# A change to a kernel

A Trainium2 kernel in Tile for eight cores. Each change is traced through the code before it is run; then its result is given, and at the end why.

## The inputs

From the reference program:

~~~python
D_MODEL = 2048
BATCH = 1
SEQ = 256
DEPTH = 2
GRID_W = 64
CTX_LEN = 256
N_MIXERS = 2
N_RET_LAYERS = (DEPTH + 1) // 2
N_ATTN_LAYERS = DEPTH // 2
RET_HEADS = 8
RET_DK = D_MODEL // RET_HEADS
RET_DV = 2 * RET_DK
RET_CHUNK = 128
RET_QK_W = RET_HEADS * RET_DK
RET_V_W = RET_HEADS * RET_DV
RET_IN = 2 * RET_QK_W + 2 * RET_V_W
ATTN_HEADS = 16
ATTN_KV_HEADS = 4
ATTN_HEAD_DIM = D_MODEL // ATTN_HEADS
ATTN_GROUP = ATTN_HEADS // ATTN_KV_HEADS
WINDOW = 128
ATTN_BLOCK = 128
ATTN_Q_W = ATTN_HEADS * ATTN_HEAD_DIM
ATTN_KV_W = ATTN_KV_HEADS * ATTN_HEAD_DIM
ATTN_IN = 2 * ATTN_Q_W + 2 * ATTN_KV_W
ROPE_BASE = 10000.0
EPS = 1e-6
NEG_INF = -1e30
kernel_name = 'hybrid_retention_swa_prefix_dit'
_drawn_inputs = setup_float32
def setup_float32(seed: int = 0) -> dict:
    key = jax.random.key(0)
    ks = jax.random.split(key, 20)
    f32 = jnp.float32
    def nrm(k, shape, s):
        return jax.random.normal(k, shape, f32) * s
    e = 5.0 + jnp.arange(RET_HEADS, dtype=f32)
    gamma_logit = jnp.log1p(-jnp.exp2(-e)) + e * math.log(2.0)
    return {
        'x': nrm(ks[0], (BATCH, SEQ, D_MODEL), 1.0),
        'c': nrm(ks[1], (BATCH, D_MODEL), 1.0),
        'ctx': nrm(ks[2], (BATCH, CTX_LEN, D_MODEL), 1.0),
        'c_ctx': nrm(ks[3], (D_MODEL,), 1.0),
        'norm_gain': 1.0 + nrm(ks[4], (DEPTH, D_MODEL), 0.1),
        'ada_w': nrm(ks[5], (DEPTH, D_MODEL, 3 * D_MODEL), 0.5 * D_MODEL ** -0.5),
        'ada_b': nrm(ks[6], (DEPTH, 3 * D_MODEL), 0.01),
        'ret_w_in': nrm(ks[7], (N_RET_LAYERS, D_MODEL, RET_IN), D_MODEL ** -0.5),
        'ret_decay_logit_fwd': gamma_logit[None] + nrm(ks[8], (N_RET_LAYERS, RET_HEADS), 0.1),
        'ret_decay_logit_bwd': gamma_logit[None] + nrm(ks[9], (N_RET_LAYERS, RET_HEADS), 0.1),
        'ret_norm_gain': 1.0 + nrm(ks[10], (N_RET_LAYERS, RET_V_W), 0.1),
        'ret_w_out': nrm(ks[11], (N_RET_LAYERS, RET_V_W, D_MODEL), RET_V_W ** -0.5),
        'attn_w_in': nrm(ks[12], (N_ATTN_LAYERS, D_MODEL, ATTN_IN), D_MODEL ** -0.5),
        'attn_q_gain': 1.0 + nrm(ks[13], (N_ATTN_LAYERS, ATTN_HEAD_DIM), 0.1),
        'attn_k_gain': 1.0 + nrm(ks[14], (N_ATTN_LAYERS, ATTN_HEAD_DIM), 0.1),
        'attn_sink': nrm(ks[15], (N_ATTN_LAYERS, ATTN_HEADS), 0.5),
        'attn_w_out': nrm(ks[16], (N_ATTN_LAYERS, ATTN_Q_W, D_MODEL), ATTN_Q_W ** -0.5),
    }
def setup_float32(seed=0):
    import zlib
    import numpy as np
    out = dict(_drawn_inputs(seed))
    spreads = {}
    factors = {'ada_b': 5.403,
     'ret_norm_gain': 2.837,
     'attn_q_gain': 8.0,
     'attn_k_gain': 8.0,
     'attn_sink': 8.0}
    for name, (base, spread) in spreads.items():
        noise = np.random.default_rng([zlib.crc32(name.encode()), seed]).standard_normal(out[name].shape)
        drawn = base * np.exp(spread * noise) if base else spread * noise
        out[name] = __import__('jax').numpy.asarray(drawn.astype(out[name].dtype))
    for name, factor in factors.items():
        out[name] = (out[name] * factor).astype(out[name].dtype)
    return out
def setup_inputs():
    return {k: jnp.asarray(v).astype(jnp.bfloat16) for k, v in setup_float32(0).items()}
~~~

## The kernel

This version passes the check below. Parts that the changes do not touch are left out, as marked.

~~~python
import numpy as np
import ml_dtypes
import concourse.bass as bass
from concourse import mybir
from contextlib import ExitStack
G = [list(range(8))]
F32 = mybir.dt.float32
BF = mybir.dt.bfloat16
AF = mybir.ActivationFunctionType
ALU = mybir.AluOpType
AX = mybir.AxisListType
EPS = 1e-6
def input_shard_spec():
    m = ("core_a", "core_b", "hbm")
    return {
        "norm_gain": (None, m),
        "ret_decay_logit_fwd": (None, m),
        "ret_decay_logit_bwd": (None, m),
        "ret_norm_gain": (None, m),
        "ret_w_out": (None, m, None),
        "attn_sink": (None, m),
        "attn_w_out": (None, None, m),
    }
# ... lines 24 to 33 left out
    sg0 = np.where(p < 64, -1.0, 1.0)
# ... lines 35 to 38 left out
    sg1 = np.where(p % 64 < 32, -1.0, 1.0)
# ... lines 40 to 43 left out
    it = np.arange(2)
# ... lines 45 to 48 left out
def kernel(tc, ins, outs):
# ... lines 50 to 59 left out
    with es:
        P1 = es.enter_context(tc.sbuf_pool(name="p1", bufs=1))
        PW = es.enter_context(tc.sbuf_pool(name="pw", bufs=1))
        PT = es.enter_context(tc.sbuf_pool(name="pt", bufs=2))
        PS = es.enter_context(tc.psum_pool(name="ps", bufs=1))
        es.enter_context(tc.manual_schedule(engines={mybir.EngineType.PE, mybir.EngineType.SP, mybir.EngineType.Activation, mybir.EngineType.DVE, mybir.EngineType.Pool}))
        def mm_ps(shape=(128, 512), dt=F32):
            return PS.tile(list(shape), dt, name="mm", tag="mm", bufs=6)
        def sm_ps(shape, dt=F32):
            return PS.tile(list(shape), dt, name="sm", tag="sm", bufs=2)
        def hold(dma, on):
            tc.add_manual_dep(
                dma.ins, on.ins.name, mybir.DependencyInfo(mybir.DependencyClass.Sync, mybir.DependencyReason.DATA), reason="issue order"
            )
        xt = [PW.tile([128, 2048], BF, name=f"xt{t}", tag="xt", bufs=4) for t in range(2)]
        def x_load(t):
            nc.sync.dma_start(out=xt[t][:], in_=(ctx, x)[t // 2][0, (t % 2) * 128 : (t % 2 + 1) * 128, :])
# ... lines 77 to 80 left out
        ident = P1.tile([128, 128], BF, name="ident")
        V = P1.tile([36, 128], BF, name="V")
        V2 = P1.tile([6, 128], BF, name="V2")
        AB = P1.tile([2, 6, 128], BF, name="AB")
# ... lines 85 to 92 left out
        lgt = P1.tile([128, 2], BF, name="lgt")
        nc.gpsimd.dma_start(out=lgt[:, 0:1], in_=ins["ret_decay_logit_fwd"][0:1, 0:1].to_broadcast([128, 1]))
        nc.gpsimd.dma_start(out=lgt[:, 1:2], in_=ins["ret_decay_logit_bwd"][0:1, 0:1].to_broadcast([128, 1]))
        sinkb = P1.tile([128, 2], BF, name="sinkb")
        nc.gpsimd.dma_start(out=sinkb[:], in_=ins["attn_sink"][0:1, 0:2].to_broadcast([128, 2]))
        def ada_load(l, w):
            t = PW.tile([128, 16, 256], BF, name="ada", tag="ada", bufs=3)
            src = ada_w[l, :, bass.ds(pid * 256 + w * 2048, 256)].rearrange("(k p) f -> p k f", p=128)
            nc.sync.dma_start(out=t[:, 0:8, :], in_=src[:, 0:8, :])
            nc.sync.dma_start(out=t[:, 8:16, :], in_=src[:, 8:16, :])
            return t
        def w_load(t, src, lo, hi):
            return nc.sync.dma_start(out=t[:, lo:hi, :], in_=src.rearrange("(k p) f -> p k f", p=128)[:, lo:hi, :])
        sc0 = ada_load(0, 1)
        xs = P1.tile([128, 2, 256], BF, name="xs")
# ... lines 108 to 113 left out
        wv = PW.tile([128, 16, 512], BF, name="wv", tag="w16a")
        wg = PW.tile([128, 16, 512], BF, name="wg", tag="w16b")
        wq = PW.tile([128, 16, 256], BF, name="wq", tag="w8a")
        wk = PW.tile([128, 16, 256], BF, name="wk", tag="w8b")
# ... lines 118 to 122 left out
        epsb = P1.tile([128, 1], F32, name="epsb")
        nc.vector.memset(epsb[:], EPS)
        lnsc = P1.tile([128, 1], F32, name="lnsc")
        nc.vector.memset(lnsc[:], float(-0.5 * np.log(128.0)))
        ones = P1.tile([128, 128], BF, name="ones")
        nc.vector.memset(ones[:], 1.0)
        def rstd_of(o, ss, n, shape, bias=0.0):
            nc.scalar.activation(o, ss, AF.Ln, scale=1.0 / n, bias=epsb[:])
            nc.scalar.activation(o, o, AF.Exp, scale=-0.5, bias=bias)
        ss = P1.tile([128, 4], F32, name="ss")
        rst0 = P1.tile([128, 4], F32, name="rst0")
        def x_sq(t):
            j = PT.tile([128, 2048], BF, name="y", tag="y")
            nc.scalar.activation(j[:], xt[t][:], AF.Square, accum_out=ss[:, t : t + 1])
        def x_fin(t):
            rstd_of(rst0[:, t : t + 1], ss[:, t : t + 1], 2048.0, [128, 1])
            nc.vector.tensor_scalar(out=xt[t][:], in0=xt[t][:], scalar1=rst0[:, t : t + 1], scalar2=None, op0=ALU.mult)
# ... lines 140 to 144 left out
        VT = P1.tile([128, 36], F32, name="VT")
        nc.vector.tensor_copy(VT[:], vps[:])
        def silu_sig(o, i, shape):
            e = PT.tile(shape, F32, name="sig_e%d" % shape[-1])
            nc.scalar.activation(e[:], i, AF.Exp, scale=-1.0)
            nc.scalar.activation(e[:], e[:], AF.Ln, bias=1.0)
            nc.scalar.activation(o, e[:], AF.Exp, scale=-1.0)
        def x_trans(xp, t):
            b = t % 2
            for k in range(16):
                nc.tensor.transpose(xp[k % 4][:, k // 4, b * 128 : (b + 1) * 128], xt[t][:, k * 128 : (k + 1) * 128], ident[:])
        def warm(n, src=None, ps=None):
            ps = ps or sm_ps((128, 512))
            for _ in range(n):
                nc.tensor.matmul(ps[:], lhsT=ident[:], rhs=xt[0][:, 0:512] if src is None else src, start=True, stop=True)
        def x_banks():
            return [mm_ps((128, 4, 256), BF) for _ in range(4)]
        m0 = P1.tile([128, 8, 10], F32, name="m0")
        m1 = P1.tile([128, 8, 12], F32, name="m1")
        md0 = P1.tile([128, 10], F32, name="md0")
        mods0 = md0[:, 0:8].rearrange("p (k w s) -> p k w s", k=2, w=2)
        mods = P1.tile([128, 2, 3, 2], F32, name="mods")
        hT = [PW.tile([128, 16, 256], BF, name=f"hT{g}", tag=f"hT{g}") for g in range(2)]
        def modulate(xp, lo, hi):
            g, s = 0, 1
            for k in range(lo, hi):
                a = m0[:, k // 2, (k % 2) * 4 + s : (k % 2) * 4 + s + 1]
                b = m0[:, k // 2, (k % 2) * 4 + 2 + s : (k % 2) * 4 + 3 + s]
                src = xp[k % 4][:, k // 4, :]
                if k % 2:
                    nc.scalar.activation(hT[g][:, k, :], src, AF.Identity, scale=a, bias=b)
                else:
                    nc.vector.tensor_scalar(out=hT[g][:, k, :], in0=src, scalar1=a, scalar2=b, op0=ALU.mult, op1=ALU.add)
        def ada_mm(t, alloc=sm_ps):
            ps = alloc((128, 2, 2))
            for d in range(2):
                for k in range(16):
                    nc.tensor.matmul(ps[:, d, :], lhsT=t[:, k, d * 128 : (d + 1) * 128], rhs=cT[:, :, k], start=(k == 0), stop=(k == 15))
            return ps
        def mod_shift(o, t, l, w, alloc=sm_ps, ps=None):
            ps = ada_mm(t, alloc) if ps is None else ps
            return nc.vector.tensor_tensor(out=o, in0=ps[:], in1=ABT[:, l * 3 + w, :].unsqueeze(2).to_broadcast([128, 2, 2]), op=ALU.add)
        def mod_scale(o, t, l, ps=None):
            tmp = PT.tile([128, 2, 2], F32, name="mtmp")
            mod_shift(tmp[:], t, l, 1, ps=ps)
            nc.vector.scalar_tensor_tensor(
                out=o, in0=tmp[:], scalar=1.0, in1=VT[:, 32 + 2 * l : 34 + 2 * l].unsqueeze(2).to_broadcast([128, 2, 2]), op0=ALU.add, op1=ALU.mult
            )
        csg = P1.tile([128, 32], F32, name="csg")
        silu_sig(csg[:], VT[:, 0:32], [128, 32])
        cT = P1.tile([128, 2, 16], BF, name="cT")
        nc.vector.tensor_tensor(out=cT[:].rearrange("p a b -> p (a b)"), in0=csg[:], in1=VT[:, 0:32], op=ALU.mult)
# ... lines 197 to 202 left out
        for t in range(2):
            jx = PT.tile([128, 256], BF, name="qb", bufs=4)
            nc.scalar.activation(jx[:], xs[:, t, :], AF.Square, accum_out=md0[:, 8 + t : 9 + t])
        abps = sm_ps((128, 6, 2), BF)
        for i in range(6):
            nc.tensor.transpose(abps[:, i, :], AB[:, i, :], ident[0:2, 0:2])
        vps2 = sm_ps((128, 6), BF)
        nc.tensor.transpose(vps2[:], V2[:], ident[0:6, 0:6])
        VT2 = P1.tile([128, 6], F32, name="VT2")
        nc.vector.tensor_copy(VT2[:], vps2[:])
        ABT = P1.tile([128, 6, 2], F32, name="ABT")
# ... lines 214 to 232 left out
        late = P1.tile([128, 1808], BF, name="late")
# ... lines 234 to 241 left out
        xo = PT.tile([128, 2048], BF, name="y", tag="y")[0:64, :]
# ... lines 243 to 247 left out
        v = P1.tile([128, 4, 512], BF, name="v")
        qT = [P1.tile([128, 2, 256], BF, name=f"qT{g}") for g in range(2)]
        kT = [P1.tile([128, 2, 256], BF, name=f"kT{g}") for g in range(2)]
        gs = [P1.tile([128, 4, 256], BF, name=f"gs{g}") for g in range(2)]
        og = [P1.tile([128, 4, 256], BF, name=f"og{g}") for g in range(2)]
        osq = [P1.tile([128, 4, 256], BF, name=f"osq{g}") for g in range(2)]
        def proj_v0(g, mid=None):
            pv = [mm_ps() for _ in range(2)]
            for k in range(16):
                if k == 10 and mid:
                    mid()
                for b in range(2):
                    nc.tensor.matmul(pv[b][:], lhsT=hT[g][:, k, b * 128 : (b + 1) * 128], rhs=wv[:, k, :], start=(k == 0), stop=(k == 15))
            for b in range(2):
                if b:
                    nc.scalar.copy(v[:, 2 * g + b, :], pv[b][:])
                else:
                    nc.vector.tensor_copy(v[:, 2 * g + b, :], pv[b][:])
        def projT0(w, c, g):
            ps = mm_ps((128, 256))
            for k in range(16):
                nc.tensor.matmul(ps[:], lhsT=w[:, k, c * 128 : (c + 1) * 128], rhs=hT[g][:, k, :], start=(k == 0), stop=(k == 15))
            return ps
        def proj_qk_ctx():
            for n in range(4):
                ps = projT0((wq, wk)[n // 2], n % 2, 0)
                nc.scalar.activation((qT, kT)[n // 2][0][:, n % 2, :], ps[:], AF.Copy, scale=(1.0 / 16.0, 1.0)[n // 2])
        def rope0(n, qb):
            c = n % 2
            dst = (qT, kT)[n // 2][1]
            sp = sm_ps((128, 256))
            nc.tensor.matmul(sp[:], lhsT=sw0, rhs=qb[:], start=True, stop=True)
            t1 = PT.tile([128, 256], F32, name="t1")
            nc.vector.tensor_tensor(out=t1[:], in0=qb[:], in1=c0[:, c, :], op=ALU.mult)
            t2 = PT.tile([128, 256], F32, name="t2")
            nc.vector.tensor_tensor(out=t2[:], in0=sp[:], in1=s0[:, c, :], op=ALU.mult)
            nc.vector.tensor_tensor(out=dst[:, c, :], in0=t1[:], in1=t2[:], op=ALU.add)
        def proj_qk_lat():
            prev = None
            for n in range(4):
                ps = projT0((wq, wk)[n // 2], n % 2, 1)
                qb = PT.tile([128, 256], BF, name="qb", bufs=4)
                nc.scalar.activation(qb[:], ps[:], AF.Copy, scale=(1.0 / 16.0, 1.0)[n // 2])
                if prev is not None:
                    rope0(*prev)
                prev = (n, qb)
            return prev
        def gate(n, g):
            ps = projT0(wg, n, g)
            sg = PT.tile([128, 256], F32, name="sg")
            silu_sig(sg[:], ps[:], [128, 256])
            nc.vector.scalar_tensor_tensor(out=gs[g][:, n, :], in0=ps[:], scalar=VT2[:, n : n + 1], in1=sg[:], op0=ALU.mult, op1=ALU.mult)
        Sm = [P1.tile([128, 2, 256], BF, name=f"Sm{i}") for i in range(3)]
        def scores(i):
            kg, qg = ((0, 0), (0, 1), (1, 1))[i]
            for jt in range(2):
                ps = sm_ps((128, 256))
                for c in range(2):
                    nc.tensor.matmul(ps[:], lhsT=kT[kg][:, c, jt * 128 : (jt + 1) * 128], rhs=qT[qg][:, c, :], start=(c == 0), stop=(c == 1))
                nc.vector.tensor_tensor(out=Sm[i][:, jt, :], in0=ps[:], in1=Mc[:, jt, (256 if i == 1 else 0) : (512 if i == 1 else 256)], op=ALU.mult)
        def ret_o(n, g):
            ps = sm_ps((128, 256))
            src = ((0, 0),) if g == 0 else ((1, 0), (2, 2))
            todo = [(i, vo, jt) for i, vo in src for jt in range(2)]
            for q, (i, vo, jt) in enumerate(todo):
                nc.tensor.matmul(ps[:], lhsT=v[:, vo + jt, n * 128 : (n + 1) * 128], rhs=Sm[i][:, jt, :], start=(q == 0), stop=(q == len(todo) - 1))
            nc.scalar.activation(osq[g][:, n, :], ps[:], AF.Square)
            nc.vector.tensor_tensor(out=og[g][:, n, :], in0=ps[:], in1=gs[g][:, n, :], op=ALU.mult)
        modulate(xpc, 0, 8)
        ssl = P1.tile([128, 2], F32, name="ssl")
        nc.vector.tensor_reduce(out=ssl[:], in_=m0[:, :, 8:10].rearrange("p r f -> p f r"), op=ALU.add, axis=AX.X)
        rstl = P1.tile([128, 2], F32, name="rstl")
        rstd_of(rstl[:], ssl[:], 2048.0, [128, 2])
# ... lines 321 to 323 left out
        h0 = P1.tile([128, 2, 256], BF, name="h0")
        def lat_h():
            ps = sm_ps((128, 2, 256), BF)
            for k2 in range(2):
                for t in range(2):
                    nc.tensor.transpose(ps[:, k2, t * 128 : (t + 1) * 128], xs[:, t, k2 * 128 : (k2 + 1) * 128], ident[:])
            for k2 in range(2):
                nc.vector.tensor_scalar(
                    out=h0[:, k2, :], in0=ps[:, k2, :], scalar1=mods0[:, k2, 0, 0:1], scalar2=mods0[:, k2, 1, 0:1], op0=ALU.mult, op1=ALU.add
                )
            inc = cc1.remote_dma_broadcast_einops(
# ... lines 335 to 339 left out
        lg = P1.tile([128, 2], F32, name="lg")
        lgn = P1.tile([128, 2], F32, name="lgn")
        lgm = P1.tile([128, 2], F32, name="lgm")
        nc.vector.tensor_scalar(out=lgm[:], in0=lgt[:], scalar1=0.0, scalar2=None, op0=ALU.min)
        nc.vector.scalar_tensor_tensor(out=lgn[:], in0=lgm[:], scalar=2.0, in1=lgt[:], op0=ALU.mult, op1=ALU.subtract)
        nc.scalar.activation(lgn[:], lgn[:], AF.Exp)
        nc.scalar.activation(lgn[:], lgn[:], AF.Ln, bias=1.0)
        nc.vector.tensor_tensor(out=lg[:], in0=lgm[:], in1=lgn[:], op=ALU.subtract)
        nlg = P1.tile([128, 2], F32, name="nlg")
        nc.vector.tensor_scalar(out=nlg[:], in0=lg[:], scalar1=-1.0, scalar2=None, op0=ALU.mult)
        lg256 = P1.tile([128, 2], F32, name="lg256")
        nc.vector.tensor_scalar(out=lg256[:], in0=lg[:], scalar1=256.0, scalar2=None, op0=ALU.mult)
        diff = PT.tile([128, 2, 256], F32, name="sa", bufs=1)
        nc.gpsimd.iota(diff[:], pattern=[[-128, 2], [1, 256]], base=0, channel_multiplier=-1, allow_small_or_imprecise_dtypes=True)
        Mc = P1.tile([128, 2, 512], F32, name="Mc", tag="Mc")
        mt = PT.tile([128, 2, 256], F32, name="sb", bufs=1)
        mt2 = PT.tile([128, 2, 256], F32, name="sc", bufs=1)
        nc.vector.tensor_scalar(out=mt[:], in0=diff[:], scalar1=0.0, scalar2=lg[:, 0:1], op0=ALU.max, op1=ALU.mult)
        nc.vector.tensor_scalar(out=mt2[:], in0=diff[:], scalar1=0.0, scalar2=nlg[:, 1:2], op0=ALU.min, op1=ALU.mult)
        nc.vector.tensor_tensor(out=mt[:], in0=mt[:], in1=mt2[:], op=ALU.add)
        nc.scalar.activation(Mc[:, :, 0:256], mt[:], AF.Exp)
        nc.scalar.activation(mt[:], diff[:], AF.Exp, scale=lg[:, 0:1], bias=lg256[:, 0:1])
        nc.scalar.activation(mt2[:], diff[:], AF.Exp, scale=nlg[:, 1:2], bias=lg256[:, 1:2])
        nc.vector.tensor_tensor(out=Mc[:, :, 256:512], in0=mt[:], in1=mt2[:], op=ALU.add)
        proj_qk_ctx()
        gate(0, 0)
# ... lines 366 to 372 left out
        rso = P1.tile([128, 4], F32, name="rso")
        def o_norm(g):
            ssp = sm_ps((128, 2))
            for b in range(2):
                for n in range(4):
                    nc.tensor.matmul(ssp[:, b : b + 1], lhsT=osq[g][:, n, b * 128 : (b + 1) * 128], rhs=ones[:, 0:1], start=(n == 0), stop=(n == 3))
            rstd_of(rso[:, 2 * g : 2 * g + 2], ssp[:], 512.0, [128, 2])
        proj_v0(1, lambda: ret_o(3, 0))
        o_norm(0)
        x0ps = mm_ps((128, 16, 64), BF)
        for d in range(16):
            nc.tensor.transpose(x0ps[:, d, :], xo[:, d * 128 : (d + 1) * 128], ident[0:64, 0:64])
        x0T = P1.tile([128, 16, 64], BF, name="x0T")
        nc.scalar.copy(x0T[:], x0ps[:])
        wo0 = PW.tile([128, 4, 2048], BF, name="wo0", tag="w16a")
        for i in range(4):
            nc.sync.dma_start(out=wo0[:, i : i + 1, :], in_=w_out[0].rearrange("(k p) f -> p k f", p=128)[:, i : i + 1, :])
        rT = [PW.tile([128, 2048], BF, name=f"rT{i}", tag="xt", bufs=4) for i in range(4)]
        h1c = PW.tile([128, 2, 8, 256], BF, name="h1c", tag="hT0")
        h1l = PW.tile([128, 2, 8, 256], BF, name="h1l")
        kvr = P1.tile([128, 4, 8, 128], BF, name="kvr")
        xr = P1.tile([128, 8, 64], BF, name="xr")
# ... lines 395 to 397 left out
        ) as cc:
# ... lines 399 to 404 left out
            wo1 = PW.tile([128, 16, 256], BF, name="wo1", tag="ada", bufs=3)
            w_load(wo1, aw_out[0], 0, 16)
            awg = PW.tile([128, 16, 256], BF, name="awg", tag="ada", bufs=3)
            w_load(awg, aw_in[0, :, bass.ds(pid * 256 + 3072, 256)], 0, 16)
            wmask = P1.tile([128, 512], BF, name="wmask")
            nc.sync.dma_start(out=wmask[:], in_=late_d[:, 1808:2320])
            last_rope = proj_qk_lat()
            awq = PW.tile([128, 16, 256], BF, name="awq", tag="w8a")
            awk = PW.tile([128, 16, 128], BF, name="awk", tag="w8b")
# ... lines 414 to 416 left out
            def w_out_tile(T, hooks={}):
                g, b = T // 2, T % 2
                y = PT.tile([128, 2048], BF, name="y", tag="y")
                for q in range(4):
# ... lines 421 to 423 left out
                    if q % 2 == 0:
                        nc.scalar.activation(y[:, q * 512 : (q + 1) * 512], ps[:], AF.Copy, scale=rso[:, T : T + 1])
                    else:
                        nc.vector.tensor_scalar(out=y[:, q * 512 : (q + 1) * 512], in0=ps[:], scalar1=rso[:, T : T + 1], scalar2=None, op0=ALU.mult)
                    if q in hooks:
# ... lines 429 to 433 left out
            xb = P1.tile([128, 16, 32], BF, name="xb")
            x1st = {}
            def x1_a(T):
                g, b = T // 2, T % 2
                s = 1 - g
                h1 = (h1c, h1l)[g]
                yps = sm_ps((128, 16, 16))
                for d in range(16):
                    nc.tensor.matmul(yps[:, d, :], lhsT=rT[T][:, d * 128 : (d + 1) * 128], rhs=sel, start=True, stop=True)
                bc = lambda w: mv[:, :, w, s].unsqueeze(2).to_broadcast([128, 16, 16])
                x1 = PT.tile([128, 16, 16], F32, name="x1")
                nc.vector.tensor_tensor(out=x1[:], in0=yps[:], in1=bc(2), op=ALU.mult)
                nc.vector.tensor_tensor(out=x1[:], in0=x1[:], in1=x0T[:, :, T * 16 : (T + 1) * 16], op=ALU.add)
                xsq = PT.tile([128, 16, 16], BF, name="xsq")
                nc.scalar.activation(xsq[:], x1[:], AF.Square)
                xa = PT.tile([128, 16, 16], F32, name="xa")
                nc.vector.tensor_tensor(out=xa[:], in0=x1[:], in1=bc(0), op=ALU.mult)
                x1st[T] = (x1, xsq, xa, bc)
            def x1_b(T):
                g, b = T // 2, T % 2
                h1 = (h1c, h1l)[g]
                x1, xsq, xa, bc = x1st[T]
                sp = sm_ps((128, 16))
                for d in range(16):
                    nc.tensor.matmul(sp[:], lhsT=ones[:], rhs=xsq[:, d, :], start=(d == 0), stop=(d == 15))
                rs = PT.tile([128, 16], F32, name="rs16")
                rstd_of(rs[:], sp[:], 2048.0, [128, 16])
                nc.vector.tensor_tensor(out=xa[:], in0=xa[:], in1=rs[:].unsqueeze(1).to_broadcast([128, 16, 16]), op=ALU.mult)
                ho = PT.tile([128, 16, 16], BF, name="ho")
                nc.vector.tensor_tensor(out=ho[:], in0=xa[:], in1=bc(1), op=ALU.add)
                inc = cc.remote_dma_broadcast_einops(
                    h1[:, b, :, :], ho[:].rearrange("p a b -> p (a b)"), remote_sem=cc.sems[4 + T], repeat="R p f -> S p R f"
                )
                cc.wait_inc(cc.sems[4 + T], inc, acquire=[h1[:, b, :, :]])
                if g == 1:
                    nc.gpsimd.tensor_copy(xb[:, :, b * 16 : (b + 1) * 16], x1[:])
            scores(1)
            rope0(*last_rope)
# ... lines 472 to 477 left out
            def fold(q):
                nc.vector.tensor_tensor(out=wo1[:, q * 2 : q * 2 + 2, :], in0=wo1[:, q * 2 : q * 2 + 2, :], in1=g1b[:].unsqueeze(1).to_broadcast([128, 2, 256]), op=ALU.mult)
            gate(3, 1)
            ret_o(2, 1)
            ret_o(3, 1)
            g1c = P1.tile([128, 2, 2], F32, name="g1c")
            mod_shift(g1c[:], gt1w, 1, 2, mm_ps)
            g1h = P1.tile([128, 2], BF, name="g1h")
            g1l = P1.tile([128, 2], F32, name="g1l")
            g1r = P1.tile([128, 2, 2, 128], BF, name="g1r")
            nc.vector.tensor_copy(g1h[:], g1c[:, :, 0])
            nc.vector.tensor_tensor(out=g1l[:], in0=g1c[:, :, 0], in1=g1h[:], op=ALU.subtract)
            nc.vector.tensor_copy(g1r[:, 0], g1h[:].unsqueeze(2).to_broadcast([128, 2, 128]))
            nc.vector.tensor_copy(g1r[:, 1], g1l[:].unsqueeze(2).to_broadcast([128, 2, 128]))
            o_norm(1)
            g1b = P1.tile([128, 256], F32, name="g1b")
            def gate_row():
                gps = sm_ps((128, 2, 128))
                for d in range(2):
                    for e in range(2):
                        nc.tensor.matmul(gps[:, d, :], lhsT=g1r[:, e, d, :], rhs=ident[:], start=(e == 0), stop=(e == 1))
                nc.scalar.copy(g1b[:], gps[:].rearrange("p a b -> p (a b)"))
            def xr_send():
                inc = cc.remote_dma_broadcast_einops(
                    xr[:], xb[:].rearrange("p (s k) t -> p s (k t)", k=2), remote_sem=cc.sems[9], rearrange="R p S f -> S p R f"
                )
                cc.wait_inc(cc.sems[9], inc, acquire=[xr[:]])
            w_out_tile(2, {0: gate_row, 1: lambda: fold(0), 2: lambda: fold(1), 3: lambda: fold(2)})
            w_out_tile(3, {q: (lambda q=q: fold(q + 3)) for q in range(4)})
            w_out_tile(0, {0: lambda: x1_a(2), 2: lambda: x1_b(2)})
            w_out_tile(1, {0: lambda: x1_a(3), 2: lambda: x1_b(3)})
            xr_send()
            kTl = P1.tile([128, 256], BF, name="kTl")
            kTc = P1.tile([128, 256], BF, name="kTc")
            qTa = P1.tile([128, 2, 256], BF, name="qTa")
            va = P1.tile([128, 4, 128], BF, name="va")
            kvo_ = P1.tile([128, 4, 128], BF, name="kvo")
# ... lines 515 to 517 left out
            def projT(ps, w, lo, g, b=None, mid=None):
                for k in range(16):
                    if k == 6 and mid:
                        mid()
                    if b is None:
                        rhs = (h1c, h1l)[g][:, :, :, k * 16 : (k + 1) * 16]
                    else:
                        rhs = (h1c, h1l)[g][:, b, :, k * 16 : (k + 1) * 16]
                    nc.tensor.matmul(ps, lhsT=w[:, k, lo : lo + 128], rhs=rhs, start=(k == 0), stop=(k == 15))
            def head_norm1(ps, gain, rope):
                sq = PT.tile([128, 256], BF, name="hsq", bufs=3)
                n = ps.shape[-1]
                nc.scalar.activation(sq[:, 0:n], ps, AF.Square)
                if not rope:
                    return sq, None
                qb = PT.tile([128, 256], BF, name="qb", bufs=4)
                nc.scalar.activation(qb[:, 0:n], ps, AF.Copy, scale=gain)
                return sq, qb
            def head_norm2(dst, ps, st, gain, bias, b=0, nh=1):
                sq, qb = st
                n = ps.shape[-1]
                sp = sm_ps((128, 512))
                nc.tensor.matmul(sp[:, 0:n], lhsT=ones[:], rhs=sq[:, 0:n], start=True, stop=True)
                if qb is not None:
                    nc.tensor.matmul(sp[:, 256 : 256 + n], lhsT=sw1, rhs=qb[:, 0:n], start=True, stop=True)
                rs = PT.tile([128, 256], F32, name="hrs")
                rstd_of(rs[:, 0:n], sp[:, 0:n], 128.0, [128, n], bias)
                if qb is None:
                    nc.vector.scalar_tensor_tensor(out=dst, in0=ps, scalar=gain, in1=rs[:, 0:n], op0=ALU.mult, op1=ALU.mult)
                    return
                tab = lambda t: t[:, b * 128 : (b + 1) * 128].unsqueeze(1).to_broadcast([128, nh, 128])
                vw = lambda a: a.rearrange("p (h t) -> p h t", h=nh)
                t1 = PT.tile([128, 256], F32, name="t1")
                nc.gpsimd.tensor_tensor(out=vw(t1[:, 0:n]), in0=vw(qb[:, 0:n]), in1=tab(c1), op=ALU.mult)
                t2 = PT.tile([128, 256], F32, name="t2")
                nc.vector.tensor_tensor(out=vw(t2[:, 0:n]), in0=vw(sp[:, 256 : 256 + n]), in1=tab(s1), op=ALU.mult)
                nc.vector.tensor_tensor(out=t1[:, 0:n], in0=t1[:, 0:n], in1=t2[:, 0:n], op=ALU.add)
                nc.vector.tensor_tensor(out=dst, in0=vw(t1[:, 0:n]), in1=vw(rs[:, 0:n]), op=ALU.mult)
            def kv_proj(t, mid=None, ps=None):
                ps = ps or mm_ps((128, 128))
                projT(ps[:], awk, 0, 1 - t // 2, t % 2, mid)
                nc.scalar.copy(kvo_[:, t, :], ps[:])
                inc = cc.remote_dma_broadcast_einops(kvr[:, t], kvo_[:, t, :], remote_sem=cc.sems[10 + t], repeat="R p f -> S p R f")
                cc.wait_inc(cc.sems[10 + t], inc, acquire=[kvr[:, t]])
            def k1(t):
                return head_norm1(kvr[:, t, bass.ds(slot_a, 1), :].rearrange("p s t -> p (s t)"), VT2[:, 5:6], t < 2)
            def k2(t, st):
                k = kvr[:, t, bass.ds(slot_v, 1), :].rearrange("p s t -> p (s t)")
                if t < 2:
                    head_norm2(kTl[:, t * 128 : (t + 1) * 128].unsqueeze(1), k, st, None, 0.0, t, 1)
                else:
                    head_norm2(kTc[:, (t - 2) * 128 : (t - 1) * 128], k, st, VT2[:, 5:6], 0.0)
            def k3_rs():
                sp = sm_ps((128, 128))
                nc.tensor.matmul(sp[:], lhsT=ones[:], rhs=sk[3][0][:, 0:128], start=True, stop=True)
                rs = PT.tile([128, 256], F32, name="hrs")
                rstd_of(rs[:, 0:128], sp[:], 128.0, [128, 128])
                sk["rs"] = rs
            def k3_out():
                k = kvr[:, 3, bass.ds(slot_v, 1), :].rearrange("p s t -> p (s t)")
                nc.vector.scalar_tensor_tensor(out=kTc[:, 128:256], in0=k, scalar=VT2[:, 5:6], in1=sk["rs"][:, 0:128], op0=ALU.mult, op1=ALU.mult)
            def v_t(lo, hi):
                tp = sm_ps((128, 4, 128), BF)
                for t in range(lo, hi):
                    nc.tensor.transpose(tp[:, t, :], kvr[:, t, bass.ds(slot_t, 1), :].rearrange("p s t -> p (s t)"), ident[:])
                return tp
            def lat_q(b, mids={}):
                pq = mm_ps((128, 2, 128))
                for h in range(2):
                    for k in range(16):
                        nc.tensor.matmul(pq[:, h, :], lhsT=awq[:, k, h * 128 : (h + 1) * 128], rhs=h1l[:, b, :, k * 16 : (k + 1) * 16], start=(k == 0), stop=(k == 15))
                        if (h, k) in mids:
                            mids[h, k]()
                pqv = pq[:].rearrange("p h t -> p (h t)")
                return pqv, head_norm1(pqv, VT2[:, 4:5], True)
            def lat_q2(b, pqv, st):
                head_norm2(qTa[:, :, b * 128 : (b + 1) * 128], pqv, st, None, lnsc[:], b, 2)
            def lat_g(b, mids={}, hs=3, pg=None):
                pg = pg or mm_ps((128, 2, 128))
                for h in range(2):
                    for k in range(16):
                        if not hs >> h & 1:
                            continue
                        nc.tensor.matmul(pg[:, h, :], lhsT=awg[:, k, h * 128 : (h + 1) * 128], rhs=h1l[:, b, :, k * 16 : (k + 1) * 16], start=(k == 0), stop=(k == 15))
                        if (h, k) in mids:
                            mids[h, k]()
                return pg
            def lat_sig(pg):
                sg = PT.tile([128, 256], F32, name="sg")
                silu_sig(sg[:], pg, [128, 256])
                return sg
            nm = P1.tile([128, 2, 2], F32, name="nm")
            mxl = P1.tile([128, 2, 2], F32, name="mxl")
            sinkf = P1.tile([128, 2], F32, name="sinkf")
            nc.vector.tensor_copy(sinkf[:], sinkb[:])
            sps = {}
            ga = P1.tile([128, 2, 2, 128], BF, name="ga")
            flat = lambda a: a.rearrange("p h t -> p (h t)")
            def gate1(b, pg):
                sg = lat_sig(pg)
                nc.vector.tensor_tensor(out=flat(ga[:, b]), in0=pg, in1=sg[:], op=ALU.mult)
            def att_s(it, h):
                ps = sps[it, h]
                q = qTa[:, h, it * 128 : (it + 1) * 128]
                nc.tensor.matmul(ps[:, 0:256], lhsT=q, rhs=kTl[:], start=True, stop=False)
                nc.tensor.matmul(ps[:, 0:256], lhsT=ident[:], rhs=wmask[:, it * 256 : (it + 1) * 256], start=False, stop=True)
                nc.tensor.matmul(ps[:, 256:384], lhsT=q, rhs=kTc[:, 0:128], start=True, stop=True)
            def att_smax(it, h):
                nc.vector.reduce_max(out=mxl[:, it, h : h + 1], in_=sps[it, h][:, 0:384], axis=AX.X)
            def att_sink(h):
                nc.vector.tensor_tensor(out=mxl[:, 0, h : h + 1], in0=mxl[:, 0, h : h + 1], in1=sinkf[:, h : h + 1], op=ALU.max)
            def s_lat(it):
                for h in range(2):
                    att_s(it, h)
            kv_proj(0)
            x1_a(0)
            q0 = lat_q(0, {(1, 5): lambda: x1_b(0)})
            x1_a(1)
            kv_proj(1)
            sk = {0: k1(0)}
            def q_mid():
                k2(0, sk[0])
                sk[1] = k1(1)
            q1 = lat_q(1, {(0, 4): lambda: x1_b(1), (0, 8): lambda: lat_q2(0, *q0), (1, 4): q_mid})
            kv_proj(2)
            k2(1, sk[1])
            lat_q2(1, *q1)
            pkv3, pg0 = mm_ps((128, 128)), mm_ps((128, 2, 128))
            for it in range(2):
                for h in range(2):
                    sps[it, h] = mm_ps()
            pg1 = mm_ps((128, 2, 128))
            kv_proj(3, None, pkv3)
            sk[2] = k1(2)
            lat_g(0, {(0, 11): lambda: k2(2, sk[2])}, 1, pg0)
            sk[3] = k1(3)
            lat_g(0, {}, 2, pg0)
            s_lat(0)
            k3_rs()
            vtp = v_t(0, 4)
            s_lat(1)
            att_smax(0, 0)
            att_smax(0, 1)
            k3_out()
            nc.vector.tensor_tensor(out=mxl[:, 0, :], in0=mxl[:, 0, :], in1=sinkf[:], op=ALU.max)
            nc.vector.tensor_copy(va[:], vtp[:])
        ogr = PW.tile([128, 2, 8, 256], BF, name="ogr", tag="hT1")
        yr = PW.tile([128, 2, 8, 256], BF, name="yr", tag="ada", bufs=3)
        oga = P1.tile([128, 2, 2, 128], BF, name="oga")
        yo = P1.tile([128, 2, 256], BF, name="yo")
        with tc.collective(replica_groups=G, shared_outs=[ogr[:], yr[:]], sems=6) as cc:
            sm = P1.tile([128, 2, 2], F32, name="sm_")
            den = P1.tile([128, 2, 2], F32, name="den")
            pes, pts = {}, {}
            def att_sc(it, h):
                q = qTa[:, h, it * 128 : (it + 1) * 128]
                nc.tensor.matmul(sps[it, h][:, 384:512], lhsT=q, rhs=kTc[:, 128:256], start=True, stop=True)
            mx = P1.tile([128, 2, 2], F32, name="mx")
            def att_mx(it, h):
                nc.vector.reduce_max(out=mx[:, it, h : h + 1], in_=sps[it, h][:, 0 if it else 384 : 512], axis=AX.X)
            def att_exp(it, h):
                oth = sinkf[:, h : h + 1] if it else mxl[:, it, h : h + 1]
                nc.vector.tensor_scalar(out=nm[:, it, h : h + 1], in0=mx[:, it, h : h + 1], scalar1=oth, scalar2=-1.0, op0=ALU.max, op1=ALU.mult)
                if h == 0:
                    pes[it] = PT.tile([128, 2, 512], BF, name="pe", tag=("sa", "sb")[it], bufs=1)
                pe = pes[it][:, h, :]
                nc.scalar.activation(pe, sps[it, h][:], AF.Exp, bias=nm[:, it, h : h + 1], accum_out=sm[:, it, h : h + 1])
            se = P1.tile([128, 2, 2], F32, name="se")
            def att_se(it):
                nc.vector.tensor_tensor(out=se[:, it, :], in0=nm[:, it, :], in1=sinkf[:], op=ALU.add)
                nc.scalar.activation(se[:, it, :], se[:, it, :], AF.Exp)
            def att_dg(it):
                dg = PT.tile([128, 2, 128], BF, name="dg", tag="hsq", bufs=3)
                for h in range(2):
                    nc.vector.tensor_scalar(out=dg[:, h, :], in0=ident[:], scalar1=den[:, it, h : h + 1], scalar2=None, op0=ALU.mult)
                return dg
            def att_bc(it, dg):
                bc = sm_ps((128, 256))
                nc.tensor.matmul(bc[:], lhsT=ones[:], rhs=flat(dg[:]), start=True, stop=True)
                return bc
            ptt = {}
            def att_t(it, h):
                tp = mm_ps((128, 4, 128), BF)
                for jt in range(4):
                    nc.tensor.transpose(tp[:, jt, :], pes[it][:, h, jt * 128 : (jt + 1) * 128], ident[:])
                if h == 0:
                    ptt[it] = PT.tile([128, 2048], BF, name="pt", tag="y")
                pt = ptt[it][:, h * 512 : (h + 1) * 512].rearrange("p (a b) -> p a b", a=4)
                (nc.scalar.copy if (it, h) == (0, 1) else nc.vector.tensor_copy)(pt, tp[:])
                pts[it, h] = pt
            ops = {}
            def att_v(it, h):
                if h == 0:
                    ops[it] = sm_ps((128, 256))
                for jt in range(4):
                    nc.tensor.matmul(ops[it][:, h * 128 : (h + 1) * 128], lhsT=va[:, jt, :], rhs=pts[it, h][:, jt, :], start=(jt == 0), stop=(jt == 3))
            def og_send(it, a, b):
                nc.vector.tensor_tensor(out=flat(oga[:, it]), in0=a, in1=b, op=ALU.mult)
                inc = cc.remote_dma_broadcast_einops(
                    ogr[:, it, :, :], oga[:, it, :, :].rearrange("p h t -> p (h t)"), remote_sem=cc.sems[it], repeat="R p f -> S p R f"
                )
                cc.wait_inc(cc.sems[it], inc, acquire=[ogr[:, it, :, :]])
            xrc = P1.tile([128, 2, 2, 8, 16], BF, name="xrc")
            for k in range(2):
                nc.gpsimd.tensor_copy(xrc[:, k], xr[:, :, k * 32 : (k + 1) * 32].rearrange("p r (b t) -> p b r t", b=2))
            pg0, pg1f = flat(pg0[:]), flat(pg1[:])
            sg0 = lat_sig(pg0)
            def s_ctx():
                for a in range(4):
                    att_sc(a // 2, a % 2)
                att_mx(0, 0)
                att_exp(0, 0)
                att_mx(0, 1)
                att_exp(0, 1)
                att_se(0)
                nc.vector.tensor_tensor(out=flat(ga[:, 0]), in0=pg0, in1=sg0[:], op=ALU.mult)
                att_mx(1, 0)
                att_exp(1, 0)
            def den_(it):
                nc.vector.tensor_tensor(out=den[:, it, :], in0=sm[:, it, :], in1=se[:, it, :], op=ALU.add)
                nc.vector.reciprocal(den[:, it, :], den[:, it, :])
            def bc_(it, dg):
                bc = att_bc(it, dg)
                nc.vector.tensor_tensor(out=flat(ga[:, it]), in0=flat(ga[:, it]), in1=bc[:], op=ALU.mult)
            lat_g(1, {(0, 7): s_ctx}, 1, pg1)
            lat_g(1, {(1, 4): lambda: att_t(0, 0), (1, 12): lambda: att_t(0, 1)}, 2, pg1)
            den_(0)
            dg0 = att_dg(0)
            att_mx(1, 1)
            att_exp(1, 1)
            att_se(1)
            bc_(0, dg0)
            att_v(0, 0)
            att_v(0, 1)
            og_send(0, ops[0][:], flat(ga[:, 0]))
            sg1 = lat_sig(pg1f)
            att_t(1, 0)
            att_t(1, 1)
            den_(1)
            dg1 = att_dg(1)
            nc.vector.tensor_tensor(out=flat(ga[:, 1]), in0=pg1f, in1=sg1[:], op=ALU.mult)
            att_v(1, 0)
            att_v(1, 1)
            bc_(1, dg1)
            og_send(1, ops[1][:], flat(ga[:, 1]))
            fold(7)
            warm(3, wmask[:], mm_ps())
            for it in range(2):
                for c in range(1 + it):
                    w = 256 >> it
                    ps = mm_ps((128, 256))
                    cs = slice(c * w, (c + 1) * w)
                    for k in range(2):
                        if it == 0 or k == c:
                            o = ps[:, (k * 128 if it == 0 else 0) :][:, 0:128]
                            nc.tensor.matmul(o, lhsT=xrc[:, k, it].rearrange("p r t -> p (r t)"), rhs=ident[:], start=(k == 0 or it == 1), stop=False)
                    for k in range(16):
                        nc.tensor.matmul(ps[:, 0:w], lhsT=ogr[:, it, k // 2, (k % 2) * 128 : (k % 2 + 1) * 128], rhs=wo1[:, k, cs], start=False, stop=(k == 15))
                    nc.scalar.copy(yo[:, it, cs], ps[:, 0:w])
                    sem = cc.sems[2 + it + c]
                    inc = cc.remote_dma_broadcast_einops(yr[:, it, :, cs], yo[:, it, cs], remote_sem=sem, repeat="R p f -> S p R f")
# ... lines 779 to 781 left out
~~~

## The check

Each version is built for the chip and then run in the instruction-level simulator with its race detector on. The run must end, and the outputs must be finite and agree with the reference within bounds. A version can fail by a data race, a semaphore race, a deadlock, NaN or inf, wrong values, a read of memory that it has not written, or a refusal by the build. The simulator fills memory that was never written with NaN and refuses most reads of bytes that still belong to an earlier tile. Tile gives a tile its slot at its first write; tiles of one tag take their slots in the order in which the code first writes them, while other ready work may be reordered; a deadlock over slots is found when the kernel is built.

## Change 1, to the kernel above

~~~diff
--- before.py
+++ after.py
@@ -602,10 +602,21 @@
                         if (h, k) in mids:
                             mids[h, k]()
                 return pg
-            def lat_sig(pg):
-                sg = PT.tile([128, 256], F32, name="sg")
-                silu_sig(sg[:], pg, [128, 256])
-                return sg
+            def gate_in(b, pg):
+                gi = PT.tile([128, 256], F32, name="gi")
+                nc.scalar.copy(gi[:], pg)
+                e = PT.tile([128, 256], F32, name="ge")
+                nc.scalar.activation(e[:], pg, AF.Exp, scale=-1.0)
+                return gi, e
+            mone = P1.tile([128, 1], F32, name="mone")
+            nc.gpsimd.memset(mone[:], -1.0)
+            def gate_mid(st):
+                e = st[1]
+                nc.gpsimd.tensor_scalar(out=e[:], in0=e[:], scalar1=1.0, scalar2=None, op0=ALU.add)
+                nc.gpsimd.tensor_tensor(out=e[:], in0=e[:], in1=mone[:].to_broadcast([128, 256]), op=ALU.pow)
+            def gate_out(b, st):
+                gi, e = st
+                nc.gpsimd.tensor_tensor(out=flat(ga[:, b]), in0=gi[:], in1=e[:], op=ALU.mult)
             nm = P1.tile([128, 2, 2], F32, name="nm")
             mxl = P1.tile([128, 2, 2], F32, name="mxl")
             sinkf = P1.tile([128, 2], F32, name="sinkf")
@@ -613,22 +624,17 @@
             sps = {}
             ga = P1.tile([128, 2, 2, 128], BF, name="ga")
             flat = lambda a: a.rearrange("p h t -> p (h t)")
-            def gate1(b, pg):
-                sg = lat_sig(pg)
-                nc.vector.tensor_tensor(out=flat(ga[:, b]), in0=pg, in1=sg[:], op=ALU.mult)
             def att_s(it, h):
                 ps = sps[it, h]
                 q = qTa[:, h, it * 128 : (it + 1) * 128]
                 nc.tensor.matmul(ps[:, 0:256], lhsT=q, rhs=kTl[:], start=True, stop=False)
                 nc.tensor.matmul(ps[:, 0:256], lhsT=ident[:], rhs=wmask[:, it * 256 : (it + 1) * 256], start=False, stop=True)
-                nc.tensor.matmul(ps[:, 256:384], lhsT=q, rhs=kTc[:, 0:128], start=True, stop=True)
+            def att_c0(it, h):
+                nc.tensor.matmul(sps[it, h][:, 256:384], lhsT=qTa[:, h, it * 128 : (it + 1) * 128], rhs=kTc[:, 0:128], start=True, stop=True)
             def att_smax(it, h):
                 nc.vector.reduce_max(out=mxl[:, it, h : h + 1], in_=sps[it, h][:, 0:384], axis=AX.X)
             def att_sink(h):
                 nc.vector.tensor_tensor(out=mxl[:, 0, h : h + 1], in0=mxl[:, 0, h : h + 1], in1=sinkf[:, h : h + 1], op=ALU.max)
-            def s_lat(it):
-                for h in range(2):
-                    att_s(it, h)
             kv_proj(0)
             x1_a(0)
             q0 = lat_q(0, {(1, 5): lambda: x1_b(0)})
@@ -651,11 +657,21 @@
             sk[2] = k1(2)
             lat_g(0, {(0, 11): lambda: k2(2, sk[2])}, 1, pg0)
             sk[3] = k1(3)
-            lat_g(0, {}, 2, pg0)
-            s_lat(0)
+            def lat_s(it):
+                att_s(it, 0)
+                att_s(it, 1)
+            lat_g(0, {(1, 12): lambda: lat_s(0)}, 2, pg0)
+            att_c0(0, 0)
+            att_c0(0, 1)
+            st0 = gate_in(0, flat(pg0[:]))
             k3_rs()
             vtp = v_t(0, 4)
-            s_lat(1)
+            lat_s(1)
+            att_c0(1, 0)
+            att_c0(1, 1)
+            nc.scalar.activation(st0[1][:], st0[1][:], AF.Ln, bias=1.0)
+            nc.scalar.activation(st0[1][:], st0[1][:], AF.Exp, scale=-1.0)
+            gate_out(0, st0)
             att_smax(0, 0)
             att_smax(0, 1)
             k3_out()
@@ -684,12 +700,12 @@
                 nc.scalar.activation(pe, sps[it, h][:], AF.Exp, bias=nm[:, it, h : h + 1], accum_out=sm[:, it, h : h + 1])
             se = P1.tile([128, 2, 2], F32, name="se")
             def att_se(it):
-                nc.vector.tensor_tensor(out=se[:, it, :], in0=nm[:, it, :], in1=sinkf[:], op=ALU.add)
-                nc.scalar.activation(se[:, it, :], se[:, it, :], AF.Exp)
-            def att_dg(it):
+                for h in range(2):
+                    nc.scalar.activation(se[:, it, h : h + 1], sinkf[:, h : h + 1], AF.Exp, bias=nm[:, it, h : h + 1])
+            def att_dg(it, eng=nc.vector):
                 dg = PT.tile([128, 2, 128], BF, name="dg", tag="hsq", bufs=3)
                 for h in range(2):
-                    nc.vector.tensor_scalar(out=dg[:, h, :], in0=ident[:], scalar1=den[:, it, h : h + 1], scalar2=None, op0=ALU.mult)
+                    eng.tensor_scalar(out=dg[:, h, :], in0=ident[:], scalar1=den[:, it, h : h + 1], scalar2=None, op0=ALU.mult)
                 return dg
             def att_bc(it, dg):
                 bc = sm_ps((128, 256))
@@ -703,7 +719,7 @@
                 if h == 0:
                     ptt[it] = PT.tile([128, 2048], BF, name="pt", tag="y")
                 pt = ptt[it][:, h * 512 : (h + 1) * 512].rearrange("p (a b) -> p a b", a=4)
-                (nc.scalar.copy if (it, h) == (0, 1) else nc.vector.tensor_copy)(pt, tp[:])
+                (nc.scalar.copy if it != h else nc.vector.tensor_copy)(pt, tp[:])
                 pts[it, h] = pt
             ops = {}
             def att_v(it, h):
@@ -720,8 +736,7 @@
             xrc = P1.tile([128, 2, 2, 8, 16], BF, name="xrc")
             for k in range(2):
                 nc.gpsimd.tensor_copy(xrc[:, k], xr[:, :, k * 32 : (k + 1) * 32].rearrange("p r (b t) -> p b r t", b=2))
-            pg0, pg1f = flat(pg0[:]), flat(pg1[:])
-            sg0 = lat_sig(pg0)
+            pg1f = flat(pg1[:])
             def s_ctx():
                 for a in range(4):
                     att_sc(a // 2, a % 2)
@@ -730,7 +745,6 @@
                 att_mx(0, 1)
                 att_exp(0, 1)
                 att_se(0)
-                nc.vector.tensor_tensor(out=flat(ga[:, 0]), in0=pg0, in1=sg0[:], op=ALU.mult)
                 att_mx(1, 0)
                 att_exp(1, 0)
             def den_(it):
@@ -742,7 +756,9 @@
             lat_g(1, {(0, 7): s_ctx}, 1, pg1)
             lat_g(1, {(1, 4): lambda: att_t(0, 0), (1, 12): lambda: att_t(0, 1)}, 2, pg1)
             den_(0)
-            dg0 = att_dg(0)
+            dg0 = att_dg(0, nc.gpsimd)
+            st1 = gate_in(1, pg1f)
+            gate_mid(st1)
             att_mx(1, 1)
             att_exp(1, 1)
             att_se(1)
@@ -750,12 +766,11 @@
             att_v(0, 0)
             att_v(0, 1)
             og_send(0, ops[0][:], flat(ga[:, 0]))
-            sg1 = lat_sig(pg1f)
+            gate_out(1, st1)
             att_t(1, 0)
             att_t(1, 1)
             den_(1)
             dg1 = att_dg(1)
-            nc.vector.tensor_tensor(out=flat(ga[:, 1]), in0=pg1f, in1=sg1[:], op=ALU.mult)
             att_v(1, 0)
             att_v(1, 1)
             bc_(1, dg1)
~~~

### Trace

1. The diff in order.
 - `lat_sig` goes. `gate_in`, `gate_mid` and `gate_out` come: new PT names `gi` and `ge`, each [128, 256] F32, and a P1 tile `mone`.
 - `gate1` and `s_lat` go. `att_s` loses its third matmul, which becomes `att_c0` on columns 256:384.
 - `lat_s(0)` runs at (1, 12) inside `lat_g(0, ..., 2, pg0)`. `gate_in(0)`, Ln, Exp and `gate_out(0)` follow in the second collective's block.
 - `att_se` becomes two Exp activations with bias `nm`.
 - `att_dg` takes an engine argument.
 - `att_t` copies on ACT where `it != h`.
 - The `sg0`, `sg1` and two `ga` products go. `gate_in(1)`, `gate_mid(st1)` and `gate_out(1)` come.

2. Names. `flat`, `ga`, `qTa` and `kTc` are bound before `kv_proj(0)`, so calls from the closures find them. `gate1` has no printed caller, and both `s_lat` calls and both `lat_sig` calls are replaced. `pg0` stays an unflattened tile, and its later readers are gone. `pg1f = flat(pg1[:])` still precedes its use. Closed.

3. Does `lat_s(0)` inside the open group of `pg0[:, 1, :]` disturb that group? A `first_mm` clears bits over its own 2 KiB bank, as the Trainium skill's PSUM page states. `sps[0, 0]` and `sps[0, 1]` are other mm tiles, each one bank, so the bits of `pg0` stay set and k = 13 to 15 still add. Half h = 0 of `pg0` was complete before h = 1 started; clearing bits leaves its data. Closed by the separate banks.

4. Groups within `sps`. Columns 0:256 get start=True, then the mask with start=False. `att_c0` afterwards writes 256:384 with start=True, after the first group is finished. `att_sc` later writes 384:512 with start=True. Every column of the 512 that Exp reads is written. `kTc[:, 0:128]` comes from `k2(2, sk[2])` at (0, 11), before `att_c0(0, 0)`. `kTl` comes from `k2(0)` and `k2(1)`, both earlier. Closed.

5. Slots of tag mm, 6 in number. First writes: `pkv3`, `pg0`, `sps[0,0]`, `sps[0,1]`, `sps[1,0]`, `sps[1,1]`; that is six. `pg1` is the seventh and takes the slot of `pkv3`, freed by `nc.scalar.copy(kvo_[:, t, :], ps[:])`. `att_t(0, 0)` is the eighth and needs `pg0`, now released by the two ACT reads in `gate_in(0)`, which stand earlier on ACT and wait only for matmuls already issued. `att_t(0, 1)` needs `sps[0,0]`, freed by `att_exp(0, 0)` at (0, 7). `att_t(1, 0)` and `(1, 1)` need `sps[0,1]` and `sps[1,0]`, whose Exp stand earlier too. No cycle.

6. Operands. `gate_mid` and `gate_out` run on GpSimd with `gi`, `e`, `mone` and `ga`, all SBUF. `att_dg(0, nc.gpsimd)` reads `ident` and `den`, SBUF as well. PSUM is read only by ACT in `gate_in`. The Trainium skill does not say whether GpSimd has a pow of two tensors; `mone` is set by memset before it is read, so the bytes at least exist.

7. Values. The first gate gives exp(-ln(1 + e)), which is 1/(1 + e). The second gives (1 + e) to the power -1, the same. `gi` times this is x times sigmoid(x). `att_se` gives exp(sink + nm), same as before. `ga[:, 0]` is written by `gate_out(0)` before `bc_(0)`, and `ga[:, 1]` by `gate_out(1)` before `bc_(1)`. Values hold.

8. Space. Does 4 KiB more fit? PT has bufs=2, so `gi` costs 2 × 1024 and `ge` 2 × 1024, plus 32 for `mone`: 4128 bytes. `sg` stays because `gate` uses it, and so does `sig_e256`. Nothing else is freed.
 PW in bytes: xt 16384, ada 24576, w16a and w16b 32768, w8a and w8b 16384, hT0, hT1 and h1l 24576. Sum 114688.

9. PT before the change: y 8192, qb 2048, mtmp 64, sig_e256 2048, sig_e32 256, t1, t2 and sg 6144, sa, sb and sc 6144, x1 2048, xsq 1024, xa 2048, rs16 128, ho 1024, hsq 1536, hrs 2048. Sum 34752.

10. P1, printed tiles only, padded to 32 bytes: ident, V and V2 768; AB 1536; lgt and sinkb 64; xs 1024; epsb, lnsc, ss and rst0 128; ones 256; VT 160; m0 320; m1 384; md0 and mods 128; csg 128; cT 64; VT2 32; ABT 64; late 3616; v 4096; qT and kT 4096; gs, og and osq 12288; Sm 3072; ssl and rstl 64; h0 1024; the five lg tiles 160; Mc 4096; rso 32; x0T 2048; kvr 8192; xr, wmask and xb 3072; g1c, g1h and g1l 96; g1r and g1b 2048; kTl and kTc 1024; qTa, va and kvo 3072; nm, mxl and sinkf 96; ga, oga and yo 3072; sm, den, mx and se 128; xrc 1024. Sum 61472.

11. Total before: 114688 + 34752 + 61472 = 210912. The Trainium skill's SBUF page gives 224 KiB less 16 KiB of descriptor scratch, about 208 KiB, which is 212992. The earlier kernel fits with at most 2080 left, and any tile in left-out lines only shrinks that. After: 210912 + 4128 = 215040, which is 2048 above 212992. The pools `P1`, `PW` and `PT` are entered together and stay open to the end, so no tag's bytes are returned. This suspicion does not close.

12. Remaining places. `dg` keeps tag `hsq` with 512 bytes in a 512-byte slot. The `att_t` copies on ACT and DVE read different mm banks. The moved Ln and Exp on `st0[1]` work in place on an SBUF tile with tracked dependencies. The first `ge` and second `ge` use separate slots.

13. Weighing. The dataflow, banks, slots and values hold. The one fault is space: two new double-buffered F32 tags add 4128 bytes where at most 2080 are free, met at the build on every schedule. The residual doubt is the exact usable limit, which is given as approximate, and second the pow on GpSimd, which could also only end in a refusal or be accepted. The forecast is a refusal for lack of SBUF.

Verdict before the run: the build refuses it (chance of passing: 17 in 100).

### Result

The version was refused by the build.

~~~text
ValueError: Not enough space for pool "pt" with 37.9375 kb per partition, max_allocated=0 in MemoryType.SB. There was 35.78125 kb per partition left
Pool allocated at kernel.py:71
~~~

## Trying a fix

Steps 8 to 11 found this. Step 9's 34752 bytes plus 4096 for `gi` and `ge` is the pool's 37.9375 kb; 35.78125 kb, 36640 bytes, is left, so 2208 must go. Tags `sg` and `sig_e256` have this size and type, and only `gate` still fills them.

~~~diff
--- before.py
+++ after.py
@@ -604,7 +604,7 @@
                 return pg
             def gate_in(b, pg):
-                gi = PT.tile([128, 256], F32, name="gi")
+                gi = PT.tile([128, 256], F32, name="gi", tag="sg")
                 nc.scalar.copy(gi[:], pg)
-                e = PT.tile([128, 256], F32, name="ge")
+                e = PT.tile([128, 256], F32, name="ge", tag="sig_e256")
                 nc.scalar.activation(e[:], pg, AF.Exp, scale=-1.0)
                 return gi, e
~~~

`pt` returns to 34752 bytes against 36640, leaving 1888. Each shared tag keeps two slots; the two gates of the collectives take one each, and the displaced tiles belong to `gate` calls whose ACT and DVE reads come before the first `gate_in`, so no slot cycle arises. What the refusal may have hidden is the GpSimd `ALU.pow` in `gate_mid`, which could be refused or give wrong values; that is the main doubt, and a moderate one. Chance of passing: 83 in 100.

The patched version passed the check.

The run confirms that 4096 bytes of new tags were the fault and that the patched version, which was not run on a chip, passes with GpSimd `pow` kept. The patch cures the fault: the bytes are no longer requested. It gives up only separate slots, so the two `gate_in` calls take turns with the tiles of `gate`. Giving `gi` and `ge` `bufs=1` instead would free 2048, 160 too few.

## Why change 1 failed

Tile sizes each tag at `bufs` times its largest tile, and a tile without `tag=` takes its name as its tag. So a new name without `tag=` or `bufs=` in a pool of two slots costs twice its size, even when an old tile of that size is no longer in use. Before the change these lines went through `lat_sig`, whose `sg` and `sig_e256` were already paid for by `gate`, and 1920 bytes were spare.

On a chip. The build refuses this version, so no program exists and nothing reaches a chip.

The trace in hindsight. Steps 8 to 11 decided it, with the PT sum of step 9 exact. Step 13 is false in "two new double-buffered F32 tags add 4128 bytes": the tags add 4096, and `mone` adds the other 32. Step 11's "2048 above 212992" is too low: the shortage is 2208. The step's "at most 2080" holds as a bound.

The doubt in steps 6 and 13 about GpSimd `pow` is settled for the check, since the patched version keeps that line.

To carry over. When a change adds tags to an SBUF pool in a kernel near the SBUF limit, add each new tag at its `bufs` times its largest tile, padded, and compare the sum over the pools open together with the limit.
